# A change to a kernel

A Trainium2 kernel in Tile for eight cores. Each change is traced through the code before it is run; then its result is given, and at the end why.

## The inputs

From the reference program:

~~~python
D_MODEL = 2048
BATCH = 1
SEQ = 256
DEPTH = 1
HEAD_DIM = 128
MOBA_HEADS = 8
MOBA_BLOCK = 256
MOBA_TOPK = 3
DSA_HEADS = 8
IDX_HEADS = 16
IDX_DIM = 64
DSA_TOPK_MAX = 256
D_FF = 4 * D_MODEL
ROPE_THETA = 10000.0
Q_CHUNK = 32
RMS_EPS = 1e-6
MOBA_W = MOBA_HEADS * HEAD_DIM
DSA_W = DSA_HEADS * HEAD_DIM
IN_SIZES = (3 * MOBA_W, 3 * DSA_W, IDX_HEADS * IDX_DIM, IDX_DIM, IDX_HEADS, D_MODEL, D_MODEL)
D_IN = 3 * MOBA_W + 3 * DSA_W + IDX_HEADS * IDX_DIM + IDX_DIM + IDX_HEADS + 2 * D_MODEL
kernel_name = 'hybrid_moba_dsa_gated_block'
_drawn_inputs = setup_float32
def setup_float32(seed: int = 0) -> dict:
    key = jax.random.key(0)
    ks = jax.random.split(key, 16)
    f32 = jnp.float32
    def nrm(k, shape, fan_in, mult=1.0):
        return jax.random.normal(k, shape, f32) * (mult * fan_in ** -0.5)
    def gain(k):
        return 1.0 + 0.02 * jax.random.normal(k, (DEPTH, D_MODEL), f32)
    return {
        'x': jax.random.normal(ks[0], (BATCH, SEQ, D_MODEL), f32),
        'c': jax.random.normal(ks[1], (BATCH, D_MODEL), f32),
        'w_ada': nrm(ks[2], (DEPTH, D_MODEL, 6 * D_MODEL), D_MODEL),
        'b_ada': 0.02 * jax.random.normal(ks[3], (DEPTH, 6 * D_MODEL), f32),
        'g_pre_mix': gain(ks[4]),
        'g_post_mix': gain(ks[5]),
        'w_in': nrm(ks[6], (DEPTH, D_MODEL, D_IN), D_MODEL),
        'w_moba_out': nrm(ks[7], (DEPTH, MOBA_W, D_MODEL), MOBA_W),
        'w_dsa_out': nrm(ks[8], (DEPTH, DSA_W, D_MODEL), DSA_W),
        'w_o': nrm(ks[9], (DEPTH, D_MODEL, D_MODEL), D_MODEL),
        'g_pre_ffn': gain(ks[10]),
        'g_post_ffn': gain(ks[11]),
        'w_ff1': nrm(ks[12], (DEPTH, D_MODEL, D_FF), D_MODEL),
        'w_ff2': nrm(ks[13], (DEPTH, D_FF, D_MODEL), D_FF),
    }
def setup_float32(seed=0):
    import zlib
    import numpy as np
    out = dict(_drawn_inputs(seed))
    spreads = {}
    factors = {'g_post_mix': 5.017, 'g_pre_ffn': 19.365, 'g_post_ffn': 22.533}
    for name, (base, spread) in spreads.items():
        noise = np.random.default_rng([zlib.crc32(name.encode()), seed]).standard_normal(out[name].shape)
        drawn = base * np.exp(spread * noise) if base else spread * noise
        out[name] = __import__('jax').numpy.asarray(drawn.astype(out[name].dtype))
    for name, factor in factors.items():
        out[name] = (out[name] * factor).astype(out[name].dtype)
    return out
def setup_inputs():
    return {k: jnp.asarray(v).astype(jnp.bfloat16) for k, v in setup_float32(0).items()}
~~~

## The kernel

This version passes the check below. Parts that the changes do not touch are left out, as marked.

~~~python
import numpy as np
import ml_dtypes
import concourse.bass as bass
from concourse import mybir
SH = ("core_a", "core_b", "hbm")
D = 2048
EPS = 1e-6
NEG = -1.0e30
def input_shard_spec():
    return {
        "w_ada": (None, SH, None),
        "c": (None, SH),
# ... lines 13 to 18 left out
def _tables():
# ... lines 20 to 33 left out
    ci, si = rope(32)
    p64 = perm(64)
    permI = np.zeros((128, 128), np.float32)
    permI[:64, :64] = p64
    permI[64:, 64:] = p64
    dupI = np.zeros((128, 128), np.float32)
    dupI[:64, :64] = np.eye(64)
    dupI[:64, 64:] = np.eye(64)
    dupP = np.zeros((128, 128), np.float32)
# ... lines 43 to 46 left out
    cb = np.where(np.arange(256)[None, None, :] <= t[:, :, None], 0.0, NEG).astype(np.float32)
    sel = np.zeros((128, 2, 32), np.float32)
    for p in range(128):
        for j in range(2):
            sel[p, j, j * 16 + p % 16] = 1.0
    blk = (q[:, None] // 8 == q[None, :] // 8).astype(np.float32) / D
# ... lines 53 to 68 stand in the diff
    for k, v in d.items():
        off[k] = (cur, v.shape[1])
        cur += v.shape[1]
        arrs.append(v)
    return off, np.concatenate(arrs, axis=1)
# ... lines 74 to 76 left out
def _body(tc, ins, outs):
    nc = tc.nc
    f32, bf = mybir.dt.float32, mybir.dt.bfloat16
    A = mybir.ActivationFunctionType
    Op = mybir.AluOpType
    AX = mybir.AxisListType
    GROUP = [list(range(8))]
    sy, ac = nc.sync, nc.scalar
    V, S, G, PE = nc.vector, nc.scalar, nc.gpsimd, nc.tensor
    eye_np, rope_np, mats_np, selc_np, pidc_np = _tables()
    roff, rnp = _pack(rope_np)
# ... lines 88 to 90 left out
    rope_d = nc.inline_tensor(rnp, name="rope_c")
    mats_d = nc.inline_tensor(mnp.astype(bfn), name="mats_c")
    selc_d = nc.inline_tensor(selc_np.astype(bfn), name="selc_c")
    pidc_d = nc.inline_tensor(pidc_np, name="pidc_c")
    x = ins["x"][0]
    w_ada = ins["w_ada"][0]
    w_in = ins["w_in"][0]
    w_mo, w_do, w_o = ins["w_moba_out"][0], ins["w_dsa_out"][0], ins["w_o"][0]
    w_ff1, w_ff2 = ins["w_ff1"][0], ins["w_ff2"][0]
    out = outs[0][0]
    from contextlib import ExitStack
# ... lines 102 to 113 stand in the diff
            return T.tile([128, 2, 256], f32, name=name, tag="f512", bufs=5)
        def pt(name, shape, dt=f32):
            return P.tile(list(shape), dt, name=name)
        def after(dma, inst):
            tc.add_manual_dep(dma.ins, inst.ins.name,
                              mybir.DependencyInfo(mybir.DependencyClass.Sync, mybir.DependencyReason.DATA),
                              reason="keeps the DMA queues short for an exchange")
            return dma
        m1r = pt("m1r", [128, 8, 32])
        m2r = [pt(f"m2r{i}", [128, 8, 32]) for i in range(2)]
        scr = pt("scr", [128, 2, 256])
        mkr = pt("mkr", [128, 2, 256], bf)
# ... lines 126 to 146 stand in the diff
        ac.dma_start(out=vec2[32:34, :], in_=ins["c"][0].rearrange("(n p) -> n p", p=128))
        ac.dma_start(out=vec1[0:96, :], in_=ins["b_ada"][0].rearrange("(n p) -> n p", p=128))
        ac.dma_start(out=vec1[96:112, :], in_=ins["g_pre_mix"][0].rearrange("(n p) -> n p", p=128))
# ... lines 150 to 155 stand in the diff
                r.append(sy.dma_start(out=dst[:, kt], in_=w_ada[kt * 128:(kt + 1) * 128, c0:c0 + n]))
# ... lines 157 to 164 stand in the diff
            s = sem if sem is not None else sems.pop(0)
            return s, cc.remote_dma_broadcast_einops(dst, src, remote_sem=s, repeat=pat)
        def a2a(dst, src, pat, sem=None):
# ... lines 168 to 186 stand in the diff
        G.memset(ones[:], 1.0)
        onesd = pt("onesd", [128, 1])
        G.memset(onesd[:], 1.0)
        ones8 = pt("ones8", [8, 128])
        G.memset(ones8[:], 1.0 / D)
# ... lines 192 to 195 left out
        V.tensor_copy(out=vec[:], in_=pv[:, 0:162])
# ... lines 197 to 201 left out
        csb = pt("csb", [128, 2, 2], bf)
        sigmoid(th[:], vec[:, 160:162])
# ... lines 204 to 216 stand in the diff
            px = ps("px", (128, 4, 256), bf)
            for i in range(4):
                kt = g * 4 + i
                for j in range(2):
                    PE.transpose(px[:, i, j * 128:(j + 1) * 128], xt[:, j, kt * 128:(kt + 1) * 128], eyeb[:])
            pxs.append(px)
        for g in range(4):
# ... lines 224 to 238 stand in the diff
            for n in range(32):
                for kt in range(2):
                    PE.matmul(pm[:, n, :], lhsT=wa[:, kt, n * 128:(n + 1) * 128], rhs=csb[:, kt, :],
                              start=kt == 0, stop=kt == 1)
            m = pt("m" + name, [128, 32])
            last = V.tensor_reduce(m[:], pm[:], axis=AX.X, op=Op.add)
            return m, last
        def ada_gather(m, dst):
            s, inc = gather(dst[:], m[:], "R p f -> S p R f")
            cc.wait_inc(s, inc, acquire=[dst[:]])
        def ada_sum(src, b, name):
            mod = pt("mod" + name, [128, 32])
            V.tensor_reduce(mod[:], src[:].rearrange("p r n -> p n r"), axis=AX.X, op=Op.add)
# ... lines 252 to 266 stand in the diff
        def Rt(k):
# ... lines 268 to 277 stand in the diff
                r.append(sy.dma_start(out=wg[:, s, hf * 8:(hf + 1) * 8],
                         in_=kview(w_in[hf * 1024:(hf + 1) * 1024, bass.ds(7248 + s * 2048 + pid * 256, 256)])))
            return r
        mod1 = ada_sum(m1r, (bada[:, 0:16], bada[:, 16:32]), "1")
# ... lines 282 to 313 stand in the diff
                pp[s_] = ps("pp", (128, 2, 256))
            for kt in range(16):
                PE.matmul(pp[s_][:, i, :], lhsT=wqkv[:, s_, kt, i * 128:(i + 1) * 128], rhs=hhi[:, kt, :],
                          start=kt == 0, stop=kt == 15)
# ... lines 318 to 320 left out
        def rope_main(s_):
            raw = T.tile([128, 2, 256], bf, name="raw")
            S.copy(out=raw[:], in_=pp[s_][:])
            pr = ps("pr", (128, 2, 256))
            PE.matmul(pr[:].rearrange("p a b -> p (a b)"), lhsT=Mb("permM"), rhs=raw[:].rearrange("p a b -> p (a b)"),
                      start=True, stop=True)
            t1, t2 = t512("t3"), t512("t4")
            res = pt(f"qk{s_}", [128, 2, 256], bf)
            V.tensor_tensor(t1[:], pp[s_][:], cmb, Op.mult)
# ... lines 330 to 385 stand in the diff
        for j in range(2):
# ... lines 387 to 393 stand in the diff
            nxt = T.tile([32, 256], f32, name="wk")
            V.max(out=m8[:], in_=cur[:])
            V.match_replace(out=nxt[:], in_to_replace=m8[:], in_values=cur[:], imm_value=-3.0e38)
# ... lines 397 to 399 left out
        s, inc = gather(mkr[:, 0, :], selm[0:16, :], "R t s -> S (R t) s")
        _, inc2 = gather(mkr[:, 1, :], selm[16:32, :], "R t s -> S (R t) s", sem=s)
        cc.wait_inc(s, inc + inc2, acquire=[mkr[:]])
        rope_main(1)
        qT, kT = qk
        pvv = ps("pvv", (128, 2, 256))
        for j in range(2):
# ... lines 407 to 417 stand in the diff
        gate = []
        def gate_proj(s_):
            pg = ps("pg", (128, 2, 256))
            for m in range(2):
# ... lines 422 to 431 stand in the diff
        units = [(i, j) for i in range(2) for j in range(2)]
        psS, st = {}, {}
# ... lines 434 to 449 left out
        for i, j in units:
            n = 128 * (j + 1)
            pb_ = T.tile([128, n], bf, name=f"pb{j}", bufs=2)
            V.reciprocal(sums[i, j][:], sums[i, j][:])
            V.tensor_scalar(pb_[:], pex[i, j][:], sums[i, j][:], None, Op.mult)
            pbs[i, j] = pb_
# ... lines 456 to 462 stand in the diff
            PE.transpose(ppt[:, 256:384], pbs[i, 1][:, 128:256], eyeb[:])
            V.tensor_copy(out=PT[:], in_=ppt[:])
            po = ps("po", (128, 256))
            PE.matmul(po[:], lhsT=v[:, 0, i * 128:(i + 1) * 128], rhs=PT[:, 0:256], start=True, stop=False)
            PE.matmul(po[:, 128:256], lhsT=v[:, 1, i * 128:(i + 1) * 128], rhs=PT[:, 256:384], start=False, stop=True)
# ... lines 468 to 483 stand in the diff
        A1, G2, AG2 = pt("A1", [128, 16]), pt("G2", [128, 16]), pt("AG2", [128, 16])
# ... lines 485 to 502 stand in the diff
            z_done = V.tensor_tensor(zT[:, m, :], z1[:], z2[:], Op.add)
            s, inc = gather(zall[:, m], zT[:, m, :], "R p t -> S p R t")
# ... lines 505 to 522 stand in the diff
                for r in range(8):
# ... lines 524 to 577 stand in the diff
                lw = T.tile([128, 16, 8], f32, name="lw")
                V.tensor_copy(out=lw[:], in_=a_[:].rearrange("p (o c h) -> p h o c", h=2, o=1)[:, hh].broadcast_to((128, 16, 8)))
                PE.matmul(pa[:, hh * 128:(hh + 1) * 128], lhsT=lw[:].rearrange("p t c -> p (t c)"), rhs=eyef[:], start=True, stop=True)
            al = pt(nm, [128, 256])
            S.copy(out=al[:], in_=pa[:])
# ... lines 583 to 588 stand in the diff
                PE.matmul(pb1[:, m:m + 1], lhsT=w1[:, kt, m * 128:(m + 1) * 128], rhs=sh2b[:, kt:kt + 1],
# ... lines 590 to 639 stand in the diff
                      start=c == 0, stop=c == 7)
        for ch in range(4):
            fs = T.tile([128, 2, 2, 256], bf, name="fs", tag="f512", bufs=5)
            for j in range(2):
# ... lines 644 to 647 left out
                dst = fs[:, j].rearrange("p c n -> p (c n)")
# ... lines 649 to 652 left out
            s = sems.pop(0)
            tot = 0
            for j in range(2):
                for c in range(2):
                    _, inc = a2a(frv[:, ch * 2 + c, j, :], fs[:, j, c, :], "R (S t) n -> S (R t) n", sem=s)
                    tot += inc
            cc.wait_inc(s, tot, acquire=[frv[:, ch * 2:ch * 2 + 2]])
            if ch == 1:
                pF = ps("pF", (128, 2, 256))
            if ch >= 1:
                fsum(ch * 2 - 2)
                fsum(ch * 2 - 1)
# ... lines 665 to 671 stand in the diff
        for j in range(2):
            V.scalar_tensor_tensor(of[:, j, :], fa[:, j, :], rF[:, j:j + 1], x1[:, j, :], Op.mult, Op.add)
        s, inc = gather(ofin, of[:].rearrange("p j n -> p (j n)"), "R p f -> S p R f")
        cc.wait_inc(s, inc, acquire=[ofin])
# ... lines 676 to 678 left out
~~~

## The check

Each version is built for the chip and then run in the instruction-level simulator with its race detector on. The run must end, and the outputs must be finite and agree with the reference within bounds. A version can fail by a data race, a semaphore race, a deadlock, NaN or inf, wrong values, a read of memory that it has not written, or a refusal by the build. The simulator fills memory that was never written with NaN and refuses most reads of bytes that still belong to an earlier tile. Tile gives a tile its slot at its first write; tiles of one tag take their slots in the order in which the code first writes them, while other ready work may be reordered; a deadlock over slots is found when the kernel is built. The race detector takes semaphore waits and drains, with what follows from them, as order. Queue order serves between TensorE's matmuls and transposes, except in the row-tile case below; on another engine it does not order a compute instruction's write after an earlier compute instruction's read, whatever the distance. It also counts as data races, when nothing orders them, two engines on one PSUM bank and 32-partition quadrant, reads included; two matmuls from different row tiles of one tiling mode into one bank and quadrant; and two Pool instructions in which different Q7 cores both read or both write the same 16 partitions, the cores being counted from each operand's start partition. A wait on an engine's compute instruction covers its earlier compute instructions. Most reads of SBUF or PSUM bytes last written under another tensor's name are refused, padding included.

## Change 1, to the kernel above

~~~diff
--- before.py
+++ after.py
@@ -53,16 +53,22 @@
     eye = np.eye(128, dtype=np.float32)
     rope_t = dict(ci=ci, si=si, cm=cm, sm=sm)
     mats = dict(permI=permI, dupI=dupI, dupP=dupP, sel=sel.reshape(128, 64), blk=blk, permM=perm(128),
-                cb=cb.reshape(128, 512))
+                cb=cb.reshape(128, 512),
+                cbp=cb.reshape(128, 2, 2, 8, 16).transpose(0, 1, 3, 2, 4).reshape(128, 512))
     selc = np.zeros((128, 8, 128), np.float32)
     for c in range(8):
         for p in range(128):
             selc[p, c, (p % 16) * 8 + c] = 1.0
-    pidc = np.zeros((8, 128, 4), np.float32)
+    pidc = np.zeros((8, 128, 84), np.float32)
     for r in range(8):
         pidc[r, 64 + 2 * r, 0] = 1.0
         pidc[r, 64 + 2 * r + 1, 1] = 1.0
         pidc[r, :, 2] = 1.0 if r < 4 else 0.0
+        for t16 in range(16):
+            pidc[r, r * 16 + t16, 4 + t16] = 1.0
+        own = np.concatenate([np.arange(16) + r * 16, np.arange(16) + r * 16 + 128])
+        pidc[r, :, 20:52] = ci[:, own]
+        pidc[r, :, 52:84] = si[:, own]
     return eye, rope_t, mats, selc.reshape(128, 1024), pidc
 def _pack(d):
     off, cur, arrs = {}, 0, []
@@ -102,12 +108,12 @@
     with ExitStack() as es:
         P = es.enter_context(tc.sbuf_pool(name="persist", bufs=1))
         W = es.enter_context(tc.sbuf_pool(name="wreg", bufs=1))
-        R = es.enter_context(tc.sbuf_pool(name="dreg", bufs=1))
-        AR = es.enter_context(tc.sbuf_pool(name="areg", bufs=1))
         T = es.enter_context(tc.sbuf_pool(name="temp", bufs=2))
         PS = es.enter_context(tc.psum_pool(name="ps", bufs=8))
         def ps(name, shape=(128, 512), dt=f32):
             return PS.tile(list(shape), dt, name=name, tag="bank")
+        def wt(name, shape, dt, kb):
+            return W.tile(list(shape), dt, name=name, offset=int(kb * 1024))
         def t256(name, n=256):
             return T.tile([128, n], f32, name=name, tag="f256", bufs=8)
         def t512(name):
@@ -126,21 +132,33 @@
         yall = pt("yall", [128, 2, 8, 256], bf)
         zall = pt("zall", [128, 2, 8, 256], bf)
         oall = yall
-        ssr = pt("ssr", [8, 256])
+        ssr = pt("ssr", [128, 8, 2])
+        kall = pt("kall", [128, 8, 2, 32], bf)
+        wall = pt("wall", [128, 8, 32])
         yL = pt("yL", [128, 2, 256], bf)
         r2r = pt("r2r", [128, 2])
         frv = zall[:].rearrange("p a r t -> p (a r t)").rearrange("p (c j n) -> p c j n", c=8, j=2)
         ofin = yall[:].rearrange("p a r t -> p (a r t)").rearrange("p (r f) -> p r f", r=8)
-        shared = [m1r, *m2r, scr, mkr, yall, zall, ssr, yL, r2r]
+        shared = [m1r, *m2r, scr, mkr, yall, zall, ssr, yL, r2r, kall, wall[64:80]]
         warm = pt("warm", [128, 1])
         V.memset(warm[:], 1.0)
-        S.activation(warm[:], warm[:], A.Ln)
+        def table(func):
+            S.activation(warm[:], warm[:], func)
+        table(A.Tanh)
         pid = sy.partition_id()
         eyeb = pt("eyeb", [128, 128], bf)
         vec1 = pt("vec1", [128, 128], bf)
         vec2 = pt("vec2", [34, 128], bf)
-        xt = AR.tile([128, 2, 2048], bf, name="xt", offset=16384)
-        wa1 = AR.tile([128, 2, 4096], bf, name="wa1", offset=0)
+        pidc = pt("pidc", [128, 84])
+        xnT = wt("xnT", [128, 16, 256], f32, 0)
+        xt = wt("xt", [128, 2, 2048], bf, 16)
+        wa1 = wt("wa1", [128, 2, 4096], bf, 24)
+        wki = wt("wki", [128, 16, 80], bf, 40)
+        wqi = wt("wqi", [128, 16, 128], bf, 42.5)
+        wkh, wkl = wt("wkh", [128, 16, 80], bf, 46.5), wt("wkl", [128, 16, 80], bf, 49)
+        wqh, wql = wt("wqh", [128, 16, 128], bf, 51.5), wt("wql", [128, 16, 128], bf, 55.5)
+        wqkv = wt("wqkv", [128, 3, 16, 256], bf, 59.5)
+        wg = wt("wg", [128, 2, 16, 256], bf, 83.5)
         for j in range(2):
             sy.dma_start(out=xt[:, j, :], in_=x[j * 128:(j + 1) * 128, :])
         ac.dma_start(out=eyeb[:], in_=eye_d[:, :])
@@ -150,6 +168,8 @@
         ac.dma_start(out=vec1[112:128, :], in_=ins["g_post_mix"][0].rearrange("(n p) -> n p", p=128))
         ac.dma_start(out=vec2[0:16, :], in_=ins["g_pre_ffn"][0].rearrange("(n p) -> n p", p=128))
         ac.dma_start(out=vec2[16:32, :], in_=ins["g_post_ffn"][0].rearrange("(n p) -> n p", p=128))
+        def kview(ap):
+            return ap.rearrange("(k p) c -> p k c", p=128)
         def load_ada(dst, c0, n):
             r = []
             for kt in range(2):
@@ -157,8 +177,14 @@
             return r
         for h in range(2):
             load_ada(wa1[:, :, h * 2048:(h + 1) * 2048], h * 2048, 2048)
+        sy.dma_start(out=pidc[:], in_=pidc_d[bass.ds(pid, 1), :, :].rearrange("o p c -> (o p) c"))
+        sy.dma_start(out=wki[:], in_=kview(w_in[:, 7168:7248]))
+        def load_wqi(hf):
+            return sy.dma_start(out=wqi[:, hf * 8:(hf + 1) * 8],
+                                in_=kview(w_in[hf * 1024:(hf + 1) * 1024, bass.ds(6144 + pid * 128, 128)]))
+        load_wqi(0)
         cc = es.enter_context(
-            tc.collective(replica_groups=GROUP, shared_outs=[s[:] for s in shared], sems=20)
+            tc.collective(replica_groups=GROUP, shared_outs=[s if isinstance(s, bass.AP) else s[:] for s in shared], sems=22)
         )
         sems = list(cc.sems)
         def gather(dst, src, pat, sem=None):
@@ -168,19 +194,11 @@
             s = sem if sem is not None else sems.pop(0)
             return s, cc.remote_dma_broadcast_einops(dst, src, remote_sem=s, rearrange=pat)
         def rsq(ap):
-            S.activation(ap, ap, A.Ln)
-            S.activation(ap, ap, A.Exp, scale=-0.5)
+            V.reciprocal(ap, ap)
+            S.activation(ap, ap, A.Sqrt)
         def sigmoid(dst, src):
-            S.activation(dst, src, A.Exp, scale=-1.0)
-            V.tensor_scalar(dst, dst, 1.0, 3.0e38, Op.add, Op.min)
-            V.reciprocal(dst, dst)
-        def kview(ap):
-            return ap.rearrange("(k p) c -> p k c", p=128)
-        wqi = W.tile([128, 16, 128], bf, name="wqi", offset=0)
-        wki = W.tile([128, 16, 80], bf, name="wki", offset=4096)
-        wqkv = W.tile([128, 3, 16, 256], bf, name="wqkv", offset=6656)
-        wg = W.tile([128, 2, 16, 256], bf, name="wg", offset=32768)
-        sy.dma_start(out=wki[:], in_=kview(w_in[:, 7168:7248]))
+            S.activation(dst, src, A.Tanh, scale=0.5)
+            V.tensor_scalar(dst, dst, 0.5, 0.5, Op.mult, Op.add)
         eyef = pt("eyef", [128, 128])
         G.tensor_copy(out=eyef[:], in_=eyeb[:])
         ones = pt("ones", [128, 128])
@@ -204,13 +222,13 @@
         V.tensor_tensor(cs[:], th[:], vec[:, 160:162], Op.mult)
         V.tensor_copy(out=csb[:, :, 0], in_=cs[:])
         V.tensor_tensor(csb[:, :, 1], cs[:], csb[:, :, 0], Op.subtract)
+        table(A.Sqrt)
         ssq = pt("ssq", [128, 2])
         rx = pt("rx", [128, 2])
         dg = pt("dg", [128, 2, 128])
-        xnT = R.tile([128, 16, 256], f32, name="xnT", offset=0)
-        sqs = [R.tile([128, 2048], bf, name="sq", offset=16384 + 4096 * j) for j in range(2)]
-        for j in range(2):
-            S.activation(sqs[j][:], xt[:, j, :], A.Square, accum_out=ssq[:, j:j + 1])
+        sqj = wt("sqj", [128, 2048], bf, 46.5)
+        for j in range(2):
+            S.activation(sqj[:], xt[:, j, :], A.Square, accum_out=ssq[:, j:j + 1])
         pxs = []
         xT = pt("xT", [128, 16, 256], bf)
         def xpose(g):
@@ -224,15 +242,8 @@
             xpose(g)
         V.tensor_scalar(rx[:], ssq[:], 1.0 / D, EPS, Op.mult, Op.add)
         rsq(rx[:])
-        for j in range(2):
-            V.tensor_scalar(dg[:, j, :], eyef[:], rx[:, j:j + 1], None, Op.mult)
-        prb = ps("prb", (128, 256))
-        PE.matmul(prb[:], lhsT=ones[:], rhs=dg[:].rearrange("p a b -> p (a b)"), start=True, stop=True)
-        rb = pt("rb", [128, 256])
-        S.copy(out=rb[:], in_=prb[:])
-        rb4 = rb[:].rearrange("p (o t) -> p o t", o=1).broadcast_to((128, 4, 256))
+        table(A.Exp)
         for g in range(4):
-            V.tensor_tensor(xnT[:, g * 4:g * 4 + 4, :], pxs[g][:], rb4, Op.mult)
             S.copy(out=xT[:, g * 4:g * 4 + 4, :], in_=pxs[g][:])
         def ada_matvec(wa, name):
             pm = ps("pm" + name, (128, 32, 2))
@@ -252,15 +263,36 @@
             V.tensor_tensor(mod[:, 0:16], mod[:, 0:16], b[0], Op.add)
             V.tensor_tensor(mod[:, 16:32], mod[:, 16:32], b[1], Op.add)
             return mod
+        sel16b = pt("sel16b", [128, 16], bf)
+        V.tensor_copy(out=sel16b[:], in_=pidc[:, 4:20])
+        pxo = ps("pxo", (128, 16, 32))
         m1, m1_done = ada_matvec(wa1, "1")
         ada_gather(m1, m1r)
-        after(sy.dma_start(out=wqi[:], in_=kview(w_in[:, bass.ds(6144 + pid * 128, 128)])), m1_done)
+        for kt in range(16):
+            for j in range(2):
+                PE.matmul(pxo[:, kt, j * 16:(j + 1) * 16], lhsT=xt[:, j, kt * 128:(kt + 1) * 128], rhs=sel16b[:],
+                          start=True, stop=True)
+        for j in range(2):
+            V.tensor_scalar(dg[:, j, :], eyef[:], rx[:, j:j + 1], None, Op.mult)
+        dgo = pt("dgo", [128, 2, 16])
+        for j in range(2):
+            V.tensor_scalar(dgo[:, j, :], pidc[:, 4:20], rx[:, j:j + 1], None, Op.mult)
+        prb = ps("prb", (128, 288))
+        PE.matmul(prb[:, 0:256], lhsT=ones[:], rhs=dg[:].rearrange("p a b -> p (a b)"), start=True, stop=True)
+        PE.matmul(prb[:, 256:288], lhsT=ones[:], rhs=dgo[:].rearrange("p a b -> p (a b)"), start=True, stop=True)
+        rba = pt("rba", [128, 288])
+        S.copy(out=rba[:], in_=prb[:])
+        rb, rbo = rba[:, 0:256], rba[:, 256:288]
+        xTo = pt("xTo", [128, 16, 32], bf)
+        V.tensor_copy(out=xTo[:], in_=pxo[:])
+        rb4 = rb.rearrange("p (o t) -> p o t", o=1).broadcast_to((128, 4, 256))
+        for g in range(4):
+            V.tensor_tensor(xnT[:, g * 4:g * 4 + 4, :], pxs[g][:], rb4, Op.mult)
+        after(load_wqi(1), m1_done)
         mats = pt("mats", [128, mnp.shape[1]], bf)
-        ropet = AR.tile([128, rnp.shape[1]], f32, name="ropet", offset=16384)
+        ropet = wt("ropet", [128, rnp.shape[1]], f32, 16)
         sy.dma_start(out=mats[:], in_=mats_d[:, :])
-        sy.dma_start(out=ropet[:], in_=rope_d[:, :])
-        pidc = pt("pidc", [128, 4])
-        sy.dma_start(out=pidc[:], in_=pidc_d[bass.ds(pid, 1), :, :].rearrange("o p c -> (o p) c"))
+        sy.dma_start(out=ropet[:, 0:512], in_=rope_d[:, 0:512])
         def Mb(k):
             o, n = moff[k]
             return mats[:, o:o + n]
@@ -268,10 +300,12 @@
             o, n = roff[k]
             return ropet[:, o:o + n]
         base = sy.snap(pid * 256 + (pid >> 2) * 2048)
-        for s in range(3):
+        def load_qkv(s):
+            r = []
             for hf in range(2):
-                sy.dma_start(out=wqkv[:, s, hf * 8:(hf + 1) * 8],
-                             in_=kview(w_in[hf * 1024:(hf + 1) * 1024, bass.ds(base + s * 1024, 256)]))
+                r.append(sy.dma_start(out=wqkv[:, s, hf * 8:(hf + 1) * 8],
+                                      in_=kview(w_in[hf * 1024:(hf + 1) * 1024, bass.ds(base + s * 1024, 256)])))
+            return r
         def load_gate(s):
             r = []
             for hf in range(2):
@@ -282,32 +316,78 @@
         sh1 = mod1[:, 0:16]
         G1 = pt("G1", [128, 16])
         V.scalar_tensor_tensor(G1[:], mod1[:, 16:32], 1.0, g_pre, Op.add, Op.mult)
-        hhi = R.tile([128, 16, 256], bf, name="hhi", offset=16384)
-        hlo = R.tile([128, 16, 256], bf, name="hlo", offset=24576)
-        pend = []
+        sh1h = pt("sh1h", [128, 16, 2], bf)
+        V.tensor_copy(out=sh1h[:, :, 0], in_=sh1)
+        V.tensor_tensor(sh1h[:, :, 1], sh1, sh1h[:, :, 0], Op.subtract)
         for kt in range(16):
-            V.tensor_scalar(hhi[:, kt, :], xnT[:, kt, :], G1[:, kt:kt + 1], sh1[:, kt:kt + 1], Op.mult, Op.add)
-            h32 = t256("h32")
-            S.activation(h32[:], xnT[:, kt, :], A.Identity, scale=G1[:, kt:kt + 1], bias=sh1[:, kt:kt + 1])
-            (G if kt % 5 in (1, 3) else V).tensor_tensor(hlo[:, kt, :], h32[:], hhi[:, kt, :], Op.subtract)
+            if kt % 2:
+                S.activation(wkh[:, kt, :], wki[:, kt, :], A.Copy, scale=G1[:, kt:kt + 1])
+            else:
+                G.tensor_scalar(wkh[:, kt, :], wki[:, kt, :], G1[:, kt:kt + 1], None, Op.mult)
+        for kt in range(16):
+            V.scalar_tensor_tensor(wkl[:, kt, :], wki[:, kt, :], G1[:, kt:kt + 1], wkh[:, kt, :], Op.mult, Op.subtract)
+        for kt in range(16):
+            S.activation(wqh[:, kt, :], wqi[:, kt, :], A.Copy, scale=G1[:, kt:kt + 1])
+        for kt in range(16):
+            V.scalar_tensor_tensor(wql[:, kt, :], wqi[:, kt, :], G1[:, kt:kt + 1], wqh[:, kt, :], Op.mult, Op.subtract)
         mf = pt("mf", [128, 3 * 128 + 64 + 128])
         G.tensor_copy(out=mf[:], in_=mats[:, 0:576])
         def Mf(k):
             o, n = moff[k]
             return mf[:, o:o + n]
+        pbk = ps("pbk", (128, 2, 2))
+        for kt in range(16):
+            PE.matmul(pbk[0:80, 0, :], lhsT=wki[:, kt, :], rhs=sh1h[:, kt, :], start=kt == 0, stop=kt == 15)
+        pk = ps("pk", (128, 32))
+        for part, w_ in enumerate((wkh, wkl)):
+            for kt in range(16):
+                PE.matmul(pk[0:80, :], lhsT=w_[:, kt, :], rhs=xTo[:, kt, :],
+                          start=part == 0 and kt == 0, stop=part == 1 and kt == 15)
+        for kt in range(16):
+            PE.matmul(pbk[:, 1, :], lhsT=wqi[:, kt, :], rhs=sh1h[:, kt, :], start=kt == 0, stop=kt == 15)
         pq = ps("pq", (128, 256))
-        pk = ps("pk", (128, 256))
-        for part, h in enumerate((hhi, hlo)):
+        def idx_q(part):
             for kt in range(16):
-                st, sp = part == 0 and kt == 0, part == 1 and kt == 15
-                PE.matmul(pk[0:80, :], lhsT=wki[:, kt, :], rhs=h[:, kt, :], start=st, stop=sp)
-            for kt in range(16):
-                st, sp = part == 0 and kt == 0, part == 1 and kt == 15
-                PE.matmul(pq[:], lhsT=wqi[:, kt, :], rhs=h[:, kt, :], start=st, stop=sp)
+                PE.matmul(pq[:], lhsT=(wqh, wql)[part][:, kt, :], rhs=xT[:, kt, :],
+                          start=part == 0 and kt == 0, stop=part == 1 and kt == 15)
+        idx_q(0)
+        bkq = pt("bkq", [128, 2])
+        V.tensor_reduce(bkq[0:80, 0:1], pbk[0:80, 0, :], axis=AX.X, op=Op.add)
+        kf = pt("kf", [80, 32])
+        V.tensor_tensor(kf[:], pk[0:80, :], rbo[0:80, :], Op.mult)
+        V.tensor_scalar(kf[:], kf[:], bkq[0:80, 0:1], None, Op.add)
+        s, inc = gather(wall[64:80], kf[64:80, :], "R p t -> S p R t")
+        cc.wait_inc(s, inc, acquire=[wall[64:80]])
+        pkd = ps("pkd", (128, 2, 32))
+        PE.matmul(pkd[:, 0, :], lhsT=Mf("dupI")[0:64, :], rhs=kf[0:64, :], start=True, stop=True)
+        PE.matmul(pkd[:, 1, :], lhsT=Mf("dupP")[0:64, :], rhs=kf[0:64, :], start=True, stop=True)
+        idx_q(1)
+        kx = pt("kx", [128, 2, 32], bf)
+        k1, k2 = pt("k1", [128, 32]), pt("k2", [128, 32])
+        V.tensor_tensor(k1[:], pkd[:, 0, :], pidc[:, 20:52], Op.mult)
+        V.tensor_tensor(k2[:], pkd[:, 1, :], pidc[:, 52:84], Op.mult)
+        V.tensor_tensor(k1[:], k1[:], k2[:], Op.add)
+        V.tensor_copy(out=kx[:, 0, :], in_=k1[:])
+        k_done = V.tensor_tensor(kx[:, 1, :], k1[:], kx[:, 0, :], Op.subtract)
+        s, inc = gather(kall[:].rearrange("p r a t -> p r (a t)"), kx[:].rearrange("p a t -> p (a t)"), "R p f -> S p R f")
+        cc.wait_inc(s, inc, acquire=[kall[:]])
+        after(load_qkv(0)[0], k_done)
+        load_qkv(1)
+        sy.dma_start(out=ropet[:, 512:1024], in_=rope_d[:, 512:1024])
+        V.tensor_reduce(bkq[:, 1:2], pbk[:, 1, :], axis=AX.X, op=Op.add)
+        hhi = pt("hhi", [128, 16, 256], bf)
+        def make_h(k0, k1_):
+            for kt in range(k0, k1_):
+                if kt % 3 == 2:
+                    S.activation(hhi[:, kt, :], xnT[:, kt, :], A.Identity, scale=G1[:, kt:kt + 1], bias=sh1[:, kt:kt + 1])
+                else:
+                    V.tensor_scalar(hhi[:, kt, :], xnT[:, kt, :], G1[:, kt:kt + 1], sh1[:, kt:kt + 1], Op.mult, Op.add)
+        make_h(0, 6)
         qf = pt("qf", [128, 256])
-        kf = pt("kf", [80, 256])
-        V.tensor_copy(out=kf[:], in_=pk[0:80, :])
-        S.copy(out=qf[:], in_=pq[:])
+        V.tensor_tensor(qf[:], pq[:], rb, Op.mult)
+        V.tensor_scalar(qf[:], qf[:], bkq[:, 1:2], None, Op.add)
+        prq = ps("prq", (128, 256))
+        PE.matmul(prq[:], lhsT=Mf("permI"), rhs=qf[:], start=True, stop=True)
         pp = [None, None]
         def qk_proj(s_, i):
             if i == 0:
@@ -330,56 +410,50 @@
             V.tensor_tensor(t2[:], pr[:], smb, Op.mult)
             G.tensor_tensor(res[:], t1[:], t2[:], Op.add)
             qk[s_] = res
-        pkd, pkr, prq, pw = ps("pkd", (128, 256)), ps("pkr", (128, 256)), ps("prq", (128, 256)), ps("pw", (128, 2, 2))
-        PE.matmul(pkd[:], lhsT=Mf("dupI")[0:64, :], rhs=kf[0:64, :], start=True, stop=True)
-        PE.matmul(pkr[:], lhsT=Mf("dupP")[0:64, :], rhs=kf[0:64, :], start=True, stop=True)
-        PE.matmul(prq[:], lhsT=Mf("permI"), rhs=qf[:], start=True, stop=True)
-        for j in range(2):
-            PE.matmul(pw[:, j, :], lhsT=kf[64:80, j * 128:(j + 1) * 128], rhs=pidc[64:80, 0:2], start=True, stop=True)
-        def split_rope(src, rot, nm):
-            t1, t2 = t256("t1"), t256("t2")
-            hi = pt(nm + "hi", [128, 256], bf)
-            lo = pt(nm + "lo", [128, 256], bf)
-            V.tensor_tensor(t1[:], src, Rt("ci"), Op.mult)
-            V.tensor_tensor(t2[:], rot, Rt("si"), Op.mult)
-            V.tensor_tensor(t1[:], t1[:], t2[:], Op.add)
-            S.copy(out=hi[:], in_=t1[:])
-            return hi, lo, t1
-        khi, klo, kt1 = split_rope(pkd[:], pkr[:], "ki")
-        qhi, qlo, qt1 = split_rope(qf[:], prq[:], "qi")
-        V.tensor_tensor(klo[:], kt1[:], khi[:], Op.subtract)
+        qt1, qt2 = t256("qt1"), t256("qt2")
+        qhi = pt("qhi", [128, 256], bf)
+        qlo = pt("qlo", [128, 256], bf)
+        V.tensor_tensor(qt1[:], qf[:], Rt("ci"), Op.mult)
+        V.tensor_tensor(qt2[:], prq[:], Rt("si"), Op.mult)
+        V.tensor_tensor(qt1[:], qt1[:], qt2[:], Op.add)
+        S.copy(out=qhi[:], in_=qt1[:])
+        make_h(6, 10)
         V.tensor_tensor(qlo[:], qt1[:], qhi[:], Op.subtract)
+        make_h(10, 16)
+        qk_proj(0, 0)
+        pw = ps("pw", (128, 2, 2))
+        wn = pt("wn", [128, 2, 8, 16])
+        G.tensor_copy(out=wn[64:80], in_=wall[64:80].rearrange("p r (j t) -> p j r t", j=2))
+        for j in range(2):
+            PE.matmul(pw[:, j, :], lhsT=wn[64:80, j].rearrange("p r t -> p (r t)"), rhs=pidc[64:80, 0:2], start=True, stop=True)
         wsb = pt("wsb", [128, 2, 2])
         V.tensor_copy(out=wsb[:], in_=pw[:])
-        qk_proj(0, 0)
-        qk_proj(0, 1)
-        sc = pt("sc", [128, 2, 256])
+        sc = wt("sc", [128, 2, 256], f32, 57.5)
         rl = []
         cb = Mb("cb").rearrange("p (j s) -> p j s", j=2)
+        cbp = Mb("cbp").rearrange("p (j s) -> p j s", j=2)
         for i in range(2):
             psc = ps("psc", (128, 2, 256))
             lo_, hi_ = i * 64, i * 64 + 64
             for j in range(2):
                 tt = slice(j * 128, j * 128 + 128)
-                PE.matmul(psc[:, j, :], lhsT=qhi[lo_:hi_, tt], rhs=khi[lo_:hi_, :], start=True, stop=False)
-                PE.matmul(psc[:, j, :], lhsT=qhi[lo_:hi_, tt], rhs=klo[lo_:hi_, :], start=False, stop=False)
-                PE.matmul(psc[:, j, :], lhsT=qlo[lo_:hi_, tt], rhs=khi[lo_:hi_, :], start=False, stop=True)
+                PE.matmul(psc[:, j, :], lhsT=qhi[lo_:hi_, tt], rhs=kall[lo_:hi_, :, 0, :], start=True, stop=False)
+                PE.matmul(psc[:, j, :], lhsT=qhi[lo_:hi_, tt], rhs=kall[lo_:hi_, :, 1, :], start=False, stop=False)
+                PE.matmul(psc[:, j, :], lhsT=qlo[lo_:hi_, tt], rhs=kall[lo_:hi_, :, 0, :], start=False, stop=True)
             r_ = t512("rl")
             S.activation(r_[:], psc[:], A.Relu)
             rl.append(r_)
             for j in range(2):
                 sc_done = V.scalar_tensor_tensor(sc[:, j, :], r_[:, j, :], wsb[:, j, i:i + 1],
-                                                 cb[:, j, :] if i == 0 else sc[:, j, :], Op.mult, Op.add)
+                                                 cbp[:, j, :] if i == 0 else sc[:, j, :], Op.mult, Op.add)
         s, inc = a2a(scr[:, 0, :], sc[:, 0, :], "R (S t) s -> S (R t) s")
         _, inc2 = a2a(scr[:, 1, :], sc[:, 1, :], "R (S t) s -> S (R t) s", sem=s)
         cc.wait_inc(s, inc + inc2, acquire=[scr[:]])
+        qk_proj(0, 1)
+        rope_main(0)
+        after(load_qkv(2)[0], sc_done)
         load_gate(0)
-        wa2 = [AR.tile([128, 2, 4096], bf, name="wa2a", offset=0)]
-        after(load_gate(1)[0], sc_done)
-        ada_a = []
-        for h, c0 in enumerate((4096, 8192)):
-            ada_a += load_ada(wa2[0][:, :, h * 2048:(h + 1) * 2048], c0, 2048)
-        rope_main(0)
+        load_gate(1)
         qk_proj(1, 0)
         pst = ps("pst", (32, 256))
         sel = Mf("sel").rearrange("p (j m) -> p j m", j=2)
@@ -387,7 +461,7 @@
             PE.matmul(pst[:], lhsT=sel[:, j, :], rhs=scr[:, j, :], start=j == 0, stop=j == 1)
         qk_proj(1, 1)
         sc0 = pt("sc0", [32, 256])
-        V.tensor_copy(out=sc0[:], in_=pst[:])
+        V.tensor_copy(out=sc0[:].rearrange("p (j r t) -> p r j t", j=2, r=8), in_=pst[:].rearrange("p (r j t) -> p r j t", r=8, j=2))
         cur = sc0
         for it in range(8):
             m8 = T.tile([32, 8], f32, name="m8")
@@ -407,11 +481,14 @@
             for kt in range(16):
                 PE.matmul(pvv[:, j, :], lhsT=hhi[:, kt, j * 128:(j + 1) * 128], rhs=wqkv[:, 2, kt, :],
                           start=kt == 0, stop=kt == 15)
-        v = pt("v", [128, 2, 256], bf)
+        v = wt("v", [128, 2, 256], bf, 55)
         S.copy(out=v[:], in_=pvv[:])
-        wout = W.tile([128, 16, 256], bf, name="wout", offset=16384)
+        wout, wo = wt("wout", [128, 16, 256], bf, 32), wt("wo", [128, 16, 256], bf, 40)
         after(sy.dma_start(out=wout[:, 0:8], in_=kview(w_mo)), sel_done)
         sy.dma_start(out=wout[:, 8:16], in_=kview(w_do))
+        wa2 = [wt("wa2a", [128, 2, 4096], bf, 0)]
+        for h, c0 in enumerate((4096, 8192)):
+            load_ada(wa2[0][:, :, h * 2048:(h + 1) * 2048], c0, 2048)
         xL = pt("xL", [128, 2, 256], bf)
         xo = x.rearrange("(j s t) (c n) -> s (t c) j n", j=2, s=8, c=8)
         sy.dma_start(out=xL[:], in_=xo[bass.ds(pid, 1)].rearrange("o p j n -> (o p) j n"))
@@ -422,10 +499,12 @@
                 for kt in range(16):
                     PE.matmul(pg[:, m, :], lhsT=wg[:, s_, kt, m * 128:(m + 1) * 128], rhs=hhi[:, kt, :],
                               start=kt == 0, stop=kt == 15)
-            gate.append(pg)
+            gt_ = wt(f"gate{s_}", [128, 2, 256], f32, 48 + 2 * s_)
+            sigmoid(gt_[:], pg[:])
+            gate.append(gt_)
         scale = 128.0 ** -0.5
         gate_proj(0)
-        madd = pt("madd", [128, 2, 256], bf)
+        madd = wt("madd", [128, 2, 256], bf, 52)
         mtmp = t512("mtmp")
         V.tensor_scalar(mtmp[:], mkr[:], pidc[:, 2:3], 1.0, Op.max, Op.subtract)
         V.scalar_tensor_tensor(madd[:], mtmp[:], -NEG, cb, Op.mult, Op.add)
@@ -456,7 +535,7 @@
         yT = pt("yT", [128, 2, 256], bf)
         y_done = None
         for i in range(2):
-            PT = pt(f"PT{i}", [128, 384], bf)
+            PT = wt(f"PT{i}", [128, 384], bf, 53 + 0.75 * i)
             ppt = ps("ppt", (128, 384), bf)
             PE.transpose(ppt[:, 0:128], pbs[i, 0][:], eyeb[:])
             PE.transpose(ppt[:, 128:256], pbs[i, 1][:, 0:128], eyeb[:])
@@ -468,16 +547,11 @@
             y_done = S.copy(out=yT[:, i, :], in_=po[:])
             s, inc = gather(yall[:, i], yT[:, i, :], "R p t -> S p R t")
             cc.wait_inc(s, inc, acquire=[yall[:, i]])
-        sg = []
-        for s_ in range(2):
-            gt_ = AR.tile([128, 2, 256], f32, name=f"gate{s_}", offset=20480 + 2048 * s_)
-            sigmoid(gt_[:], gate[s_][:])
-            sg.append(gt_)
-        wo = W.tile([128, 16, 256], bf, name="wo", offset=24576)
+        sg = gate
+        table(A.Sqrt)
         after(sy.dma_start(out=wo[:], in_=kview(w_o)), y_done)
-        wa2.append(W.tile([128, 2, 4096], bf, name="wa2b", offset=0))
-        for h, c0 in enumerate((6144, 10240)):
-            load_ada(wa2[1][:, :, h * 2048:(h + 1) * 2048], c0, 2048)
+        wa2.append(wt("wa2b", [128, 2, 4096], bf, 16))
+        load_ada(wa2[1][:, :, 0:2048], 6144, 2048)
         m2, _ = ada_matvec(wa2[0], "2")
         ada_gather(m2, m2r[0])
         mod2 = ada_sum(m2r[0], (bada[:, 32:48], bada[:, 64:80]), "2")
@@ -485,18 +559,18 @@
         V.tensor_tensor(A1[:], mod2[:, 0:16], g_post, Op.mult)
         V.scalar_tensor_tensor(G2[:], mod2[:, 16:32], 1.0, g2_pre, Op.add, Op.mult)
         V.tensor_tensor(AG2[:], A1[:], G2[:], Op.mult)
-        xG = AR.tile([128, 16, 256], bf, name="xG", offset=0)
+        xG = wt("xG", [128, 16, 256], bf, 92)
         zT = pt("zT", [128, 2, 256], bf)
         pab = [ps("pab", (128, 2, 256)) for _ in range(2)]
         z_done = None
-        for m in range(2):
-            for br in range(2):
-                idx = 0
-                for i in range(2):
+        for i in range(2):
+            for m in range(2):
+                for br in range(2):
                     for r in range(4):
                         PE.matmul(pab[m][:, br, :], lhsT=wout[:, br * 8 + r * 2 + i, m * 128:(m + 1) * 128],
-                                  rhs=yall[:, i, br * 4 + r, :], start=idx == 0, stop=idx == 7)
-                        idx += 1
+                                  rhs=yall[:, i, br * 4 + r, :], start=i == 0 and br == 0 and r == 0,
+                                  stop=i == 1 and br == 1 and r == 3)
+        for m in range(2):
             z1, z2 = t256("z1"), t256("z2")
             V.tensor_tensor(z1[:], pab[m][:, 0, :], sg[0][:, m, :], Op.mult)
             V.tensor_tensor(z2[:], pab[m][:, 1, :], sg[1][:, m, :], Op.mult)
@@ -505,18 +579,17 @@
             cc.wait_inc(s, inc, acquire=[zall[:, m]])
         for kt in range(16):
             V.tensor_scalar(xG[:, kt, :], xT[:, kt, :], G2[:, kt:kt + 1], None, Op.mult)
-        w1 = R.tile([128, 16, 1024], bf, name="w1", offset=0)
+        after(load_ada(wa2[1][:, :, 2048:4096], 10240, 2048)[0], z_done)
+        m3, m3_done = ada_matvec(wa2[1], "3")
+        ada_gather(m3, m2r[1])
+        w1 = wt("w1", [128, 16, 1024], bf, 0)
         w1v = w_ff1.rearrange("(r n p) c -> n p r c", p=128, n=2)
         w1t = w1[:].rearrange("p (r n) c -> n p r c", n=2)
         def load_w1(n, h):
             return sy.dma_start(out=w1t[n, :, h * 4:h * 4 + 4], in_=w1v[n, :, h * 4:h * 4 + 4])
-        after(load_w1(0, 0), z_done)
-        load_w1(0, 1)
-        m3, _ = ada_matvec(wa2[1], "3")
-        ada_gather(m3, m2r[1])
         yo = pt("yo", [128, 2, 256], bf)
         sq2 = t512("sq2")
-        pss = ps("pss", (1, 256))
+        pss = ps("pss", (128, 2))
         poo = [ps("poo", (128, 256)) for _ in range(2)]
         for hf in range(2):
             for n in range(2):
@@ -524,54 +597,40 @@
                     PE.matmul(poo[n][:], lhsT=wo[:, r * 2 + hf, n * 128:(n + 1) * 128], rhs=zall[:, hf, r, :],
                               start=hf == 0 and r == 0, stop=hf == 1 and r == 7)
         for n in range(2):
-            V.tensor_copy(out=yo[:, n, :], in_=poo[n][:])
-            yo_done = S.activation(sq2[:, n, :], poo[n][:], A.Square)
+            yo_done = V.tensor_copy(out=yo[:, n, :], in_=poo[n][:])
             s, inc = gather(oall[:, n], yo[:, n, :], "R p t -> S p R t")
             cc.wait_inc(s, inc, acquire=[oall[:, n]])
-            PE.matmul(pss[:], lhsT=onesd[:], rhs=sq2[:, n, :], start=n == 0, stop=n == 1)
-        ss1 = pt("ss1", [1, 256])
-        S.copy(out=ss1[:], in_=pss[:])
-        s, inc = gather(ssr[:], ss1[:], "R p t -> S (R p) t")
+            S.activation(sq2[:, n, :], poo[n][:], A.Square)
+        for j in range(2):
+            for n in range(2):
+                PE.matmul(pss[:, j:j + 1], lhsT=sq2[:, n, j * 128:(j + 1) * 128], rhs=onesd[:], start=n == 0, stop=n == 1)
+        ss1 = pt("ss1", [128, 2])
+        ss_done = V.tensor_copy(out=ss1[:], in_=pss[:])
+        s, inc = gather(ssr[:], ss1[:], "R p t -> S p R t")
         cc.wait_inc(s, inc, acquire=[ssr[:]])
-        after(load_w1(1, 0), yo_done)
+        pyt = ps("pyt", (128, 2, 256), bf)
+        for n in range(2):
+            for j in range(2):
+                PE.transpose(pyt[:, j, n * 128:(n + 1) * 128], yo[:, n, j * 128:(j + 1) * 128], eyeb[:])
+        yr = pt("yr", [128, 2, 256], bf)
+        yr_done = S.copy(out=yr[:], in_=pyt[:])
+        s, inc = a2a(yL[:, 0, :], yr[:, 0, :], "R (S t) n -> S (t R) n")
+        _, inc2 = a2a(yL[:, 1, :], yr[:, 1, :], "R (S t) n -> S (t R) n", sem=s)
+        cc.wait_inc(s, inc + inc2, acquire=[yL[:]])
+        after(load_w1(0, 0), yr_done)
+        load_w1(0, 1)
+        load_w1(1, 0)
         load_w1(1, 1)
-        w2s = [W.tile([128, 4, 2048], bf, name=f"w2{i}", offset=32768 * i) for i in range(2)]
+        w2s = [wt(f"w2{i}", [128, 4, 2048], bf, 60 + 16 * i) for i in range(2)]
         for ch in range(4):
             for q in range(2):
                 sy.dma_start(out=w2s[q][:, :, ch * 512:(ch + 1) * 512], in_=kview(w_ff2[q * 512:(q + 1) * 512, ch * 512:(ch + 1) * 512]))
         selc = pt("selc", [128, 8, 128], bf)
         sy.dma_start(out=selc[:].rearrange("p c m -> p (c m)"), in_=selc_d[:, :])
-        pyt = ps("pyt", (128, 2, 256), bf)
-        for n in range(2):
-            for j in range(2):
-                PE.transpose(pyt[:, j, n * 128:(n + 1) * 128], yo[:, n, j * 128:(j + 1) * 128], eyeb[:])
-        yr = pt("yr", [128, 2, 256], bf)
-        S.copy(out=yr[:], in_=pyt[:])
-        s, inc = a2a(yL[:, 0, :], yr[:, 0, :], "R (S t) n -> S (t R) n")
-        _, inc2 = a2a(yL[:, 1, :], yr[:, 1, :], "R (S t) n -> S (t R) n", sem=s)
-        cc.wait_inc(s, inc + inc2, acquire=[yL[:]])
-        pr1 = ps("pr1", (128, 256))
-        PE.matmul(pr1[:], lhsT=ones8[:], rhs=ssr[:], start=True, stop=True)
-        r1b = pt("r1b", [128, 256])
-        V.tensor_scalar(r1b[:], pr1[:], EPS, None, Op.add)
-        rsq(r1b[:])
-        u = AR.tile([128, 16, 256], bf, name="u", offset=8192)
-        pf = [ps("pf", (128, 2, 256)) for _ in range(4)]
-        order = [(n, r) for n in range(2) for r in range(8)]
-        for n, r in order:
-            kt = r * 2 + n
-            t1 = t256("ut")
-            V.scalar_tensor_tensor(t1[:], oall[:, n, r, :], AG2[:, kt:kt + 1], r1b[:], Op.mult, Op.mult)
-            V.tensor_tensor(u[:, kt, :], t1[:], xG[:, kt, :], Op.add)
         mod3 = ada_sum(m2r[1], (bada[:, 48:64], bada[:, 80:96]), "3")
         A2, sh2b = pt("A2", [128, 16]), pt("sh2b", [128, 16], bf)
         V.tensor_tensor(A2[:], mod3[:, 16:32], g2_post, Op.mult)
         V.tensor_copy(out=sh2b[:], in_=mod3[:, 0:16])
-        for q, (n, r) in enumerate(order[:12]):
-            kt = r * 2 + n
-            for m in range(8):
-                PE.matmul(pf[m // 2][:, m % 2, :], lhsT=w1[:, kt, m * 128:(m + 1) * 128], rhs=u[:, kt, :],
-                          start=q == 0 and m % 2 == 0, stop=False)
         def row_bc(a_, nm):
             pa = ps("pa", (128, 256))
             for hh in range(2):
@@ -583,6 +642,64 @@
             return al
         A1L = row_bc(A1, "A1L")
         A2L = row_bc(A2, "A2L")
+        r1 = pt("r1", [128, 2])
+        V.tensor_reduce(r1[:], ssr[:].rearrange("p r j -> p j r"), axis=AX.X, op=Op.add)
+        V.tensor_scalar(r1[:], r1[:], 1.0 / D, EPS, Op.mult, Op.add)
+        rsq(r1[:])
+        dg1 = pt("dg1", [128, 2, 128])
+        for j in range(2):
+            V.tensor_scalar(dg1[:, j, :], eyef[:], r1[:, j:j + 1], None, Op.mult)
+        pr1 = ps("pr1", (128, 256))
+        PE.matmul(pr1[:], lhsT=ones[:], rhs=dg1[:].rearrange("p a b -> p (a b)"), start=True, stop=True)
+        r1b = pt("r1b", [128, 256])
+        S.copy(out=r1b[:], in_=pr1[:])
+        def row_sq(src, nm):
+            s2 = pt(nm + "s", [128, 2])
+            for j in range(2):
+                jk = T.tile([128, 256], bf, name="jk")
+                S.activation(jk[:], src[:, j, :], A.Square, accum_out=s2[:, j:j + 1])
+            pb = ps("p" + nm, (128, 2))
+            return pb, s2
+        def row_mm(pb, s2):
+            PE.matmul(pb[:], lhsT=Mf("blk"), rhs=s2[:], start=True, stop=True)
+        def row_fin(dst, pb):
+            V.tensor_scalar(dst[:], pb[:], EPS, None, Op.add)
+            rsq(dst[:])
+        u = wt("u", [128, 16, 256], bf, 48)
+        pf = [ps("pf", (128, 2, 256)) for _ in range(4)]
+        order = [(n, r) for n in range(2) for r in range(8)]
+        rL, r2 = pt("rL", [128, 2]), pt("r2", [128, 2])
+        x1 = pt("x1", [128, 2, 256])
+        dg2 = pt("dg2", [128, 2, 128])
+        pbL, sL = row_sq(yL, "rL1")
+        pb2 = s22 = None
+        for q, (n, r) in enumerate(order):
+            kt = r * 2 + n
+            t1 = t256("ut")
+            V.scalar_tensor_tensor(t1[:], oall[:, n, r, :], AG2[:, kt:kt + 1], r1b[:], Op.mult, Op.mult)
+            V.tensor_tensor(u[:, kt, :], t1[:], xG[:, kt, :], Op.add)
+            if q < 12:
+                for m in range(8):
+                    PE.matmul(pf[m // 2][:, m % 2, :], lhsT=w1[:, kt, m * 128:(m + 1) * 128], rhs=u[:, kt, :],
+                              start=q == 0 and m % 2 == 0, stop=False)
+            if q == 1:
+                row_mm(pbL, sL)
+            if q == 2:
+                row_fin(rL, pbL)
+            if q == 3:
+                for j in range(2):
+                    V.scalar_tensor_tensor(x1[:, j, :], yL[:, j, :], rL[:, j:j + 1], A1L[:], Op.mult, Op.mult)
+                V.tensor_tensor(x1[:], x1[:], xL[:], Op.add)
+                pb2, s22 = row_sq(x1, "rL2")
+            if q == 6:
+                row_mm(pb2, s22)
+            if q == 7:
+                row_fin(r2, pb2)
+                s, inc = gather(r2r[:], r2[::8, :], "R t j -> S (R t) j")
+                cc.wait_inc(s, inc, acquire=[r2r[:]])
+            if q == 13:
+                for j in range(2):
+                    V.tensor_scalar(dg2[:, j, :], eyef[:], r2r[:, j:j + 1], None, Op.mult)
         pb1 = ps("pb1", (128, 8))
         for m in range(8):
             for kt in range(16):
@@ -590,50 +707,26 @@
                           start=kt == 0, stop=kt == 15)
         b1 = pt("b1", [128, 8])
         S.copy(out=b1[:], in_=pb1[:])
-        def row_rms(src, nm, dst):
-            s2 = pt(nm + "s", [128, 2])
-            for j in range(2):
-                jk = T.tile([128, 256], bf, name="jk")
-                S.activation(jk[:], src[:, j, :], A.Square, accum_out=s2[:, j:j + 1])
-            pb = ps("p" + nm, (128, 2))
-            PE.matmul(pb[:], lhsT=Mf("blk"), rhs=s2[:], start=True, stop=True)
-            V.tensor_scalar(dst[:], pb[:], EPS, None, Op.add)
-            rsq(dst[:])
-        rL = pt("rL", [128, 2])
-        row_rms(yL, "rL1", rL)
-        x1 = pt("x1", [128, 2, 256])
-        for j in range(2):
-            V.scalar_tensor_tensor(x1[:, j, :], yL[:, j, :], rL[:, j:j + 1], A1L[:], Op.mult, Op.mult)
-        V.tensor_tensor(x1[:], x1[:], xL[:], Op.add)
-        r2 = pt("r2", [128, 2])
-        row_rms(x1, "rL2", r2)
-        r2c = pt("r2c", [128, 2])
-        s, inc = gather(r2r[:], r2[::8, :], "R t j -> S (R t) j")
-        cc.wait_inc(s, inc, acquire=[r2r[:]])
-        dg2 = pt("dg2", [128, 2, 128])
-        for j in range(2):
-            V.tensor_scalar(dg2[:, j, :], eyef[:], r2r[:, j:j + 1], None, Op.mult)
-        for m in range(0, 4):
+        pr2 = ps("pr2", (128, 256))
+        PE.matmul(pr2[:], lhsT=ones[:], rhs=dg2[:].rearrange("p a b -> p (a b)"), start=True, stop=True)
+        r2b = pt("r2b", [128, 256])
+        S.copy(out=r2b[:], in_=pr2[:])
+        for m in range(8):
             for q, (n, r) in enumerate(order[12:]):
                 kt = r * 2 + n
                 PE.matmul(pf[m // 2][:, m % 2, :], lhsT=w1[:, kt, m * 128:(m + 1) * 128], rhs=u[:, kt, :],
                           start=False, stop=q == 3 and m % 2 == 1)
-        pr2 = ps("pr2", (128, 256))
-        PE.matmul(pr2[:], lhsT=ones[:], rhs=dg2[:].rearrange("p a b -> p (a b)"), start=True, stop=True)
-        r2b = pt("r2b", [128, 256])
-        S.copy(out=r2b[:], in_=pr2[:])
-        for m in range(4, 8):
-            for q, (n, r) in enumerate(order[12:]):
-                kt = r * 2 + n
-                PE.matmul(pf[m // 2][:, m % 2, :], lhsT=w1[:, kt, m * 128:(m + 1) * 128], rhs=u[:, kt, :],
-                          start=False, stop=q == 3 and m % 2 == 1)
-        act = AR.tile([128, 8, 256], bf, name="act", offset=16384)
-        for m in range(8):
-            t1 = t256("ft")
-            t2 = T.tile([128, 256], bf, name="fr", bufs=3)
-            V.tensor_tensor(t1[:], pf[m // 2][:, m % 2, :], r2b[:], Op.mult)
-            S.activation(t2[:], t1[:], A.Relu, bias=b1[:, m:m + 1])
-            V.tensor_tensor(act[:, m, :], t2[:], t2[:], Op.mult)
+        act = wt("act", [128, 8, 256], bf, 56)
+        prev = None
+        for m in range(9):
+            if m < 8:
+                t1 = t256("ft")
+                t2 = T.tile([128, 256], bf, name="fr", bufs=3)
+                V.tensor_tensor(t1[:], pf[m // 2][:, m % 2, :], r2b[:], Op.mult)
+                S.activation(t2[:], t1[:], A.Relu, bias=b1[:, m:m + 1])
+            if m > 0:
+                V.tensor_tensor(act[:, m - 1, :], prev[:], prev[:], Op.mult)
+            prev = t2
         pF = None
         def fsum(c):
             PE.matmul(pF[:].rearrange("p a b -> p (a b)"), lhsT=selc[:, c, :], rhs=frv[:, c].rearrange("p a b -> p (a b)"),
@@ -665,7 +758,9 @@
         fsum(6)
         fsum(7)
         rF = pt("rF", [128, 2])
-        row_rms(pF, "rL3", rF)
+        pb3, s3 = row_sq(pF, "rL3")
+        row_mm(pb3, s3)
+        row_fin(rF, pb3)
         fa = t512("fa")
         V.tensor_tensor(fa[:], pF[:], A2L[:].rearrange("p (o n) -> p o n", o=1).broadcast_to((128, 2, 256)), Op.mult)
         of = pt("of", [128, 2, 256], bf)
~~~

### Trace

1. The hunks, in order.
 - Tables: `cbp` (a column-permuted `cb`); `pidc` grows from 4 to 84 columns.
 - Pools: `R` and `AR` go, and `wt` places tiles in `W` by KiB offset.
 - Shared buffers: `ssr` is reshaped; `kall` and `wall[64:80]` are new; semaphores go from 20 to 22.
 - Start: `table`, early loads of `pidc`, `wki` and half of `wqi`; `rsq` becomes reciprocal then Sqrt; `sigmoid` uses Tanh; one `sqj`.
 - Normalisation moves behind `ada_matvec(wa1, "1")`; `pxo`, `dgo` and `xTo` hold the core's 32 tokens.
 - Indexer: weights scaled by `G1` and split into hi/lo, bias through `pbk`, keys for own tokens, gathers to `wall` and `kall`, copy to `wn`.
 - Scores use `kall`/`cbp`; `sc0` is un-permuted; loads are reordered.
 - Gates go to SBUF at once; the `pab` loop has `i` outside.
 - `pss` is `[128,2]`; the `yL` exchange moves earlier; `row_rms` is split and interleaved; the `act` loop is skewed.

2. Do the `W` regions overlap while both tiles are live? In KiB: xnT 0–16, xt 16–24, wa1 24–40, wki 40–42.5, wqi 42.5–46.5, wkh 46.5–49, wkl 49–51.5, wqh 51.5–55.5, wql 55.5–59.5, wqkv 59.5–83.5, wg 83.5–99.5. None of these overlap.
 - `sqj` 46.5–50.5 precedes `wkh`/`wkl`.
 - `ropet` 16–20 (1024 fp32) comes after the `pxo` reads of `xt`.
 - `sc` 57.5–59.5 follows `idx_q(1)`, the last read of `wql`. `v` 55–56 is later still.
 - `wa2a` 0–16 is loaded after `make_h(10, 16)`; `wout` 32–40 lies on the dead `wa1`; `wo` 40–48 on dead indexer weights.
 - Gates 48–52, `madd` 52–53, `PT` 53–54.5 and `v` 55–56 are disjoint.
 - `wa2b` 16–32 comes after `rope_main(1)`; `w1` 0–32 after `ada_matvec(wa2[1], "3")`.
 - `xG` 92–100 lies on the second half of `wg`, used by then. `w2s` fills 60–92 and touches neither `xG` nor `act` 56–60.
 - `u` 48–56 is written after the gates, `PT` and `v` were last read.
 Each old tile's last access stands before its successor's first write in the code, so no slot cycle forms here.

3. Space: before, the regions took about 64 + 32 + 24 KiB; now `W` ends at 100. `hhi` adds 8 KiB to `P`; the other additions and removals are about 1 KiB each. Growth does not arise.

4. Is each new read preceded by a full write? `ropet[:, 0:512]` covers `ci` and `si`; `512:1024` is loaded before `rope_main(0)`. Both halves of `wqi` land before `wqh` is computed. `wkh` gets all 16 kt, odd by ACT and even by Pool. `wall` is read only at 64:80, and `wn` is written and read only there. `kf` has 80 written rows.

5. PSUM slots, tag `bank`, 8: four `px` stay live until the late `xnT` products; then `pm1`, `pxo` (2 KiB) and `prb` (1152 bytes) are first written, making seven. `pbk` comes after those releases in the code. Late, the four `pf`, `prL1`, `prL2`, `pb1` and `pr2` make at most eight, each with its reader close by. No first write needs a slot whose release lies behind it.

6. Written bits. `prb` and `pxo` use start=True on disjoint columns without later accumulation. In `pbk` group 0 ends before group 1's start clears the bank's bits, and data stays. `pss` runs j=0 to completion before j=1. In `pab`, start falls only at i=0, br=0, r=0; br=1 finds clear bits and overwrites, then i=1 accumulates. The Trainium skill's PSUM page gives exactly that: bits are cleared bank-wide and a clear bit means overwrite.

7. Indexer algebra. h = x·rx·G1 + sh1, so k = (G1·w)ᵀx · rx + wᵀsh1. `kf` multiplies `pk` by `rbo` and adds `bkq`. For r=3, j=1, t=5 the token is 128+48+5=181: `pidc[3, 53, 9]` is 1, and `own[21]` is 181. It matches. The query side uses `rb` and `bkq[:, 1:2]`, reduced before use.

8. Column order of scores: `kall[lo_:hi_, :, 0, :]` runs r, j, t. `cbp` reshapes s to (j, r, t) and transposes to (r, j, t), the same order. `sc0` reads `(r j t)` and writes `(j r t)`, restoring it before top-k. `wn` is j, r, t, natural token order for `pw`. The moving operand has free shape 8×32 against 256 flat output columns: counts agree, and the Trainium skill does not say more of a shape rule.

9. Semaphores popped in printed code: m1r 1, wall 1, kall 1, scr 1, mkr 1, yall 2, m2r[0] 1, zall 2, m2r[1] 1, oall 2, ssr 1, yL 1, r2r 1, frv 4, ofin 1, which is 21, within 22. Each exchange has its own, so no wait mixes increments.

10. Remote reuse: `oall` aliases `yall`. A core sends `oall` only after both `zall` halves arrived from everyone, which each core sends after its `pab` matmuls. `ofin` on `yall` follows the frv exchange, after `u`. `frv` on `zall` follows `r2r`, after `poo`. All ordered through waits.

11. Load queue: `after(load_qkv(0)[0], k_done)` needs `mats` and `pidc`, issued earlier. `after(load_qkv(2)[0], sc_done)` needs `ropet[:, 0:512]` and qkv 0. `after(load_w1(0, 0), yr_done)` needs `wo`, earlier. No circle.

12. Pool: `G.tensor_copy(out=wn[64:80], ...)` starts at partition 64, so counted from the start core 0 serves 64–79, where 128-partition Pool instructions use core 4. Could a neighbour conflict? The `wkh` scalings feed `pk`, then `kf`, then the `wall` exchange that `wn` waits for. `mf` feeds `pkd`, `kx` and the `kall` gather, earlier in the code. The later `res` add waits on V, whose `wsb` waited on PE's `pw`, which waited on `wn`. That chain holds if these keep code order. No other Pool access touches the bytes of `wn`.

13. Activations: the sqrt input is a reciprocal of a positive mean plus EPS; the tanh form equals the sigmoid. `A.Copy` with a `[128,1]` scale is within what ACTIVATE takes. `row_fin(r2, pb2)` at q=7 precedes the `r2r` gather, and `dg2` at q=13 follows its wait. In the `act` loop m=8 only squares `prev` of m=7, with three `fr` buffers.

14. Weighing: no certain fault found. The riskiest new access is the 64-based Pool copy into `wn`, closed by the `wall` exchange and the `kall` gather before it and by `pw`→`wsb` after it; next is the 8×32 moving operand. The forecast is a pass, with a data race on Pool cores as the leading alternative.

Verdict before the run: it passes the check (chance of passing: 66 in 100).

### Result

The version passed the check.

## Why change 1 passed

A near version deadlocked:

~~~text
concourse.bass_interp.DeadlockException: Deadlock detected!
Tile act_1636 (needed by I-1645, InstTensorTensor from kernel.py::728) is waiting for a slot of tag 'offset=57344 bytes=4096 bufs=1 align_bytes=32' of pool 'wreg' (bufs=1); live tiles on the bytes of that tag's free slots: w20_1239.
If tiles on the same bytes must be live at the same time, give one of them other bytes, for example with offset= or a larger ring window.
Core 0, ins I-1648, InstTensorTensor from kernel.py::725 deadlocked waiting for instruction I-1645, InstTensorTensor from kernel.py::728 to start in instruction I-1648
[cut]
~~~

From that version to this one:

~~~diff
--- before.py
+++ after.py
@@ -560,5 +560,5 @@
         V.scalar_tensor_tensor(G2[:], mod2[:, 16:32], 1.0, g2_pre, Op.add, Op.mult)
         V.tensor_tensor(AG2[:], A1[:], G2[:], Op.mult)
-        xG = wt("xG", [128, 16, 256], bf, 91.5)
+        xG = wt("xG", [128, 16, 256], bf, 92)
         zT = pt("zT", [128, 2, 256], bf)
         pab = [ps("pab", (128, 2, 256)) for _ in range(2)]
@@ -622,5 +622,5 @@
         load_w1(1, 0)
         load_w1(1, 1)
-        w2s = [wt(f"w2{i}", [128, 4, 2048], bf, 59.5 + 16 * i) for i in range(2)]
+        w2s = [wt(f"w2{i}", [128, 4, 2048], bf, 60 + 16 * i) for i in range(2)]
         for ch in range(4):
             for q in range(2):
~~~

The place most likely to break is the border between `act` and the first `w2s` tile. `act` is `wt("act", [128, 8, 256], bf, 56)`: 4096 bytes per partition, 57344 to 61440. `w2s` now starts at 60 KiB, exactly 61440, so the two share no byte.

In the near version `w20` started at 59.5 KiB, 60928, and overlapped the last 512 bytes of `act`. The loads into `w2s` stand before the first write of `act`, so `w20` held those bytes. The message shows `w20` still live when `act` needs its slot. The readers of `w2s` are in lines left out; they are most likely the second feed-forward matmuls, which need `act` as well. That closes the circle: `act` waits for `w20`, and `w20` for work that needs `act`.

The message says this: `act_1636`, needed by I-1645, waits for `offset=57344 bytes=4096` while `w20_1239` is live. I-1648 waiting for I-1645 is likely a later Vector instruction stuck behind it.

The second tile now ends at 92 KiB, so `xG` moves there from 91.5 and still clears it; leaving `xG` at 91.5 was not run. The kernel before the change kept `act` in `AR` and `w2s` in `W`, which are separate pools.

The deciding rule comes from the message: tiles that must be live together need different bytes. By the check's own terms, a deadlock over slots is found when the kernel is built.

On a chip. No chip run of this version is shown, and a pass in the simulator leaves that open.

The trace in hindsight. The forecast was right. Step 2 decided it: "`w2s` fills 60–92 and touches neither `xG` nor `act` 56–60", which recounts correctly. Step 14 ranked the Pool copy into `wn` as the riskiest access, while the near version broke at this border.

Step 3 is false at "about 64 + 32 + 24 KiB": the old `W` ended at 49152 bytes, 48 KiB (`wg` at 32768 plus 16384), so the sum was 104. `W` at 100 saves 4 KiB while `hhi` alone adds 8, so "Growth does not arise" did not follow. Nor are the other changes all about 1 KiB: `sc` alone takes 2 KiB out of `P`. In step 2, `xG` 92–100 does not lie wholly on the second half of `wg`, which is 91.5–99.5; its last 512 bytes lie past `wg`, which does no harm.

The pass settles, for the simulator, the 8×32 moving operand and the Pool order of step 12.

To carry over. When tiles are placed by hand at fixed offsets in one pool, add up start and end in bytes for every pair that must be live together, here an activation tile beside weights loaded before it is written. An overlap of 512 bytes was enough to deadlock.
